# A change to a kernel

A Trainium2 kernel in Tile for eight cores. Each change is traced through the code before it is run; then its result is given, and at the end why.

## The inputs

From the reference program:

~~~python
D_MODEL = 1024
BATCH = 1
SEQ = 256
DEPTH = 2
HEAD_DIM = 64
N_HEADS = D_MODEL // HEAD_DIM
H_FOX = N_HEADS // 4
H_DSA = N_HEADS // 4
H_DIL = N_HEADS // 4
H_MOBA = N_HEADS - H_FOX - H_DSA - H_DIL
IDX_HEADS = 8
IDX_DIM = 32
DSA_TOPK = 256
DIL_PATTERNS = ((128, 1), (512, 4), (2048, 16))
MOBA_BLOCK = 256
MOBA_TOPK = 3
Q_BLOCK = 128
MOBA_Q_BLOCK = 64
D_FF = 4 * D_MODEL
ROPE_THETA = 10000.0
LN_EPS = 1e-5
DEEPNORM_ALPHA = (2.0 * DEPTH) ** 0.25
DEEPNORM_BETA = (8.0 * DEPTH) ** -0.25
ATTN_SCALE = HEAD_DIM ** -0.5
SPLIT_SIZES = (
    H_FOX * HEAD_DIM, H_FOX * HEAD_DIM, H_FOX * HEAD_DIM, H_FOX,
    H_DSA * HEAD_DIM, H_DSA * HEAD_DIM, H_DSA * HEAD_DIM,
    IDX_HEADS * IDX_DIM, IDX_DIM, IDX_HEADS,
    H_DIL * HEAD_DIM, H_DIL * HEAD_DIM, H_DIL * HEAD_DIM,
    H_MOBA * HEAD_DIM, H_MOBA * HEAD_DIM, H_MOBA * HEAD_DIM,
)
D_IN = sum(SPLIT_SIZES)
kernel_name = "hymba_style_fox_dsa_dilated_moba_trunk"
F32 = jnp.float32
def setup_float32(seed: int = 0) -> dict:
    key = jax.random.key(0)
    ks = jax.random.split(key, 11)
    nrm = jax.random.normal
    x = nrm(ks[0], (BATCH, SEQ, D_MODEL), F32)
    w_in = nrm(ks[1], (DEPTH, D_MODEL, D_IN), F32) * D_MODEL ** -0.5
    b_f = 3.0 + 0.5 * nrm(ks[2], (DEPTH, H_FOX), F32)
    w_o = nrm(ks[3], (DEPTH, D_MODEL, D_MODEL), F32) * (D_MODEL ** -0.5 * DEEPNORM_BETA)
    ln1_g = 1.0 + 0.02 * nrm(ks[4], (DEPTH, D_MODEL), F32)
    ln1_b = 0.02 * nrm(ks[5], (DEPTH, D_MODEL), F32)
    w_up = nrm(ks[6], (DEPTH, D_MODEL, D_FF), F32) * D_MODEL ** -0.5
    w_down = nrm(ks[7], (DEPTH, D_FF, D_MODEL), F32) * (D_FF ** -0.5 * DEEPNORM_BETA)
    ln2_g = 1.0 + 0.02 * nrm(ks[8], (DEPTH, D_MODEL), F32)
    ln2_b = 0.02 * nrm(ks[9], (DEPTH, D_MODEL), F32)
    return {"x": x, "w_in": w_in, "b_f": b_f, "w_o": w_o, "ln1_g": ln1_g, "ln1_b": ln1_b,
            "w_up": w_up, "w_down": w_down, "ln2_g": ln2_g, "ln2_b": ln2_b}
def setup_float32(seed=0):
    import zlib
    import numpy as np
    out = dict(_drawn_inputs(seed))
    spreads = {}
    factors = {'b_f': 27.544}
    for name, (base, spread) in spreads.items():
        noise = np.random.default_rng([zlib.crc32(name.encode()), seed]).standard_normal(out[name].shape)
        drawn = base * np.exp(spread * noise) if base else spread * noise
        out[name] = __import__('jax').numpy.asarray(drawn.astype(out[name].dtype))
    for name, factor in factors.items():
        out[name] = (out[name] * factor).astype(out[name].dtype)
    return out
def setup_inputs():
    return {k: jnp.asarray(v).astype(jnp.bfloat16) for k, v in setup_float32(0).items()}
~~~

## The kernel

This version passes the check below.

~~~python
import math
import numpy as np
import ml_dtypes
import concourse.bass as bass
from concourse import mybir
ALL = ("core_a", "core_b", "hbm")
G = [list(range(8))]
BF = mybir.dt.bfloat16
F32 = mybir.dt.float32
ACT = mybir.ActivationFunctionType
ALU = mybir.AluOpType
AX = mybir.AxisListType
NEG = -1.0e30
EPS = 1e-5
ALPHA = 4.0 ** 0.25
T = 256
D = 1024
EARLY = ["IDENT", "REPL", "SELL", "MASKH", "KCS", "SELM"]
EARLY_COLS = [128, 128, 32, 16, 256, 256]
LATE = ["COS", "SIN", "PERM"]
LATE_COLS = [256, 256, 128]
BIAS = ["CAUS", "DHI", "DLO"]
BIAS_COLS = [256, 256, 256]
FP = ["CMASK", "SELF"]
FP_COLS = [128, 128]
OWN = ["COSI", "SINI"]
OWN_COLS = [32, 32]
def _place(names, cols, which):
    out, off = {}, 0
    for n, c in zip(names, cols):
        out[n] = (which, off, off + c)
        off += c
    return out, off
P_EARLY, N_EARLY = _place(EARLY, EARLY_COLS, 0)
P_LATE, N_LATE = _place(LATE, LATE_COLS, 1)
P_FP, N_FP = _place(FP, FP_COLS, 2)
P_OWN, N_OWN = _place(OWN, OWN_COLS, 3)
P_BIAS, N_BIAS = _place(BIAS, BIAS_COLS, 4)
PLACE = {**P_EARLY, **P_LATE, **P_FP, **P_OWN, **P_BIAS}
def input_shard_spec():
    return {
        "w_up": (None, None, ALL),
        "w_down": (None, ALL, None),
    }
def _tables():
    arrs = [np.zeros((8, 128, n), np.float64) for n in (N_EARLY, N_LATE, N_FP, N_OWN, N_BIAS)]
    t = np.arange(T)
    p = np.arange(128)
    inv64 = 10000.0 ** (-np.arange(32) / 32.0)
    inv32 = 10000.0 ** (-np.arange(16) / 16.0)
    for r in range(8):
        kind = r // 2
        def b(n, rows=slice(None)):
            which, lo_, hi_ = PLACE[n]
            return arrs[which][r, rows, lo_:hi_]
        if kind == 0:
            b("COS")[:] = 1.0
        else:
            ang = inv64[p % 32][:, None] * t[None, :]
            b("COS")[:] = np.cos(ang)
            b("SIN")[:] = np.sin(ang) * np.where((p % 64) < 32, 1.0, -1.0)[:, None]
        q, k = (32 * r + p % 32)[:, None], t[None, :]
        causal = k <= q
        cnt = (causal & (q - k <= 128)) * 1 + (causal & ((q - k) % 4 == 0)) + (causal & ((q - k) % 16 == 0))
        dil = np.where(cnt > 0, np.log(np.maximum(cnt, 1)), NEG)
        hi = dil.astype(ml_dtypes.bfloat16).astype(np.float64)
        b("DHI")[:] = hi
        b("DLO")[:] = np.where(dil > -1, dil - hi, 0.0)
        b("CAUS")[:] = np.where(causal, 0.0, NEG)
        b("PERM")[p, (p // 64) * 64 + (p % 64 + 32) % 64] = 1.0
        b("IDENT")[p, p] = 1.0
        b("REPL")[p % 32, p] = 1.0
        b("SELL")[p, p % 32] = 1.0
        for g in range(2):
            b("MASKH")[p, g * 8 + 4 * g + p // 32] = 1.0
        for c in range(2):
            b("SELM")[32 * c + p % 32, 128 * c + p] = 1.0
        e = np.arange(32)
        angk = inv32[e % 16][:, None] * t[None, :]
        b("KCS", slice(0, 32))[:] = np.cos(angk)
        b("KCS", slice(32, 64))[:] = np.sin(angk) * np.where(e < 16, -1.0, 1.0)[:, None]
        rows = np.arange(64)
        kk = (rows // 32)[:, None] * 128 + np.arange(128)[None, :]
        qq = 32 * r + (rows % 32)[:, None]
        b("CMASK", slice(0, 64))[:] = np.where(kk <= qq, -kk * 1e-30, NEG)
        own = 32 * r + np.arange(32)
        ango = own[:, None] * inv32[e % 16][None, :]
        b("COSI", slice(0, 32))[:] = np.cos(ango)
        b("SINI", slice(0, 32))[:] = np.sin(ango) * np.where(e < 16, -1.0, 1.0)[None, :]
        for h in range(4):
            b("SELF")[64 + h, 32 * h:32 * h + 32] = 1.0
    return arrs[0].astype(ml_dtypes.bfloat16), arrs[1].astype(ml_dtypes.bfloat16), \
        arrs[2].astype(np.float32), arrs[3].astype(np.float32), arrs[4].astype(ml_dtypes.bfloat16)
def kernel(tc, ins, outs):
    nc = tc.nc
    tabs = [nc.inline_tensor(a, name=f"tab{i}") for i, a in enumerate(_tables())]
    pid = nc.partition_id()
    x_d = ins["x"].rearrange("a t d -> (a t) d")
    w_in, w_o, w_up, w_dn = ins["w_in"], ins["w_o"], ins["w_up"], ins["w_down"]
    kind = pid // 2
    par = pid % 2
    off_q = kind * 768 + ((kind + 3) // 4) * 4 + (kind // 2) * 296 + par * 128
    with tc.sbuf_pool(name="w", bufs=1) as wp, tc.sbuf_pool(name="act", bufs=1) as ap, \
            tc.sbuf_pool(name="one", bufs=1) as one, tc.psum_pool(name="ps", bufs=7) as pp, \
            tc.psum_pool(name="warm", bufs=1) as pw, \
            tc.manual_schedule(engines={mybir.EngineType.PE, mybir.EngineType.SP, mybir.EngineType.DVE, mybir.EngineType.Activation}):
        def ps(dt=F32):
            return pp.tile([128, 512 if dt == F32 else 1024], dt, tag="ps", name="ps")
        def after(dma, inst):
            if inst is not None:
                tc.add_manual_dep(dma.ins, inst.ins.name,
                                  mybir.DependencyInfo(mybir.DependencyClass.Sync, mybir.DependencyReason.DATA),
                                  reason="load window")
        W = [{}, {}]
        def load_qkv(l, nms, gate=None):
            wl = w_in[l].rearrange("(o p) c -> p o c", p=128)
            for nm in nms:
                W[l][nm] = wp.tile([128, 8, 128], BF, name=f"w{nm}{l}")
                after(nc.sync.dma_start(out=W[l][nm][:], in_=wl[:, :, bass.ds(off_q + "qkv".index(nm) * 256, 128)]), gate)
        def load_proj(l, gate=None):
            d = W[l]
            wl = w_in[l].rearrange("(o p) c -> p o c", p=128)
            d["idx"] = wp.tile([128, 8, 296], BF, name=f"widx{l}")
            d["kif"] = wp.tile([128, 8, 68], BF, name=f"wkif{l}")
            after(nc.sync.dma_start(out=d["idx"][:], in_=wl[:, :, 1540:1836]), gate)
            d["fa"] = wp.tile([128, 8, 4], BF, name=f"wfa{l}")
            if l == 1:
                nc.sync.dma_start(out=d["fa"][:], in_=wl[:, :, 768:772])
            nc.gpsimd.tensor_copy(d["kif"][:, :, 0:32], d["idx"][:, :, 256:288])
            nc.gpsimd.tensor_copy(d["kif"][:, :, 32:48], d["idx"][:, :, 272:288])
            nc.gpsimd.tensor_copy(d["kif"][:, :, 48:64], d["idx"][:, :, 256:272])
            if l == 1:
                join_fa(1)
        def join_fa(l):
            nc.gpsimd.tensor_copy(W[l]["kif"][:, :, 64:68], W[l]["fa"][:])
        def load_mat(l, nm, src, n, c, pieces, gate=None, part=None):
            if nm not in W[l]:
                W[l][nm] = wp.tile([128, n, c], BF, name=f"w{nm}{l}")
            t = W[l][nm]
            src = src.rearrange("(o p) c -> p o c", p=128)
            step = n // pieces
            for i in part if part is not None else range(pieces):
                sl = slice(i * step, (i + 1) * step)
                after(nc.sync.dma_start(out=t[:, sl, :], in_=src[:, sl, :]), gate)
        xown_r = one.tile([32, D], BF, name="xown_r")
        nc.sync.dma_start(out=xown_r[:], in_=x_d[bass.ds(pid * 32, 32), :])
        tb_s = []
        for nm, n, dt_ in (("ce", N_EARLY, BF), ("cl", N_LATE, BF), ("cf", N_FP, F32), ("ci", N_OWN, F32), ("cb", N_BIAS, BF)):
            tb_s.append(one.tile([128, n], dt_, name=nm))
        def load_tab(eng, i, rows=128):
            eng.dma_start(out=tb_s[i][0:rows, :], in_=tabs[i][bass.ds(pid, 1), 0:rows, :].rearrange("a p c -> (a p) c"))
        nc.vector.memset(tb_s[2][:], 0.0)
        load_tab(nc.scalar, 0)
        load_proj(0)
        xrow = one.tile([128, 2, D], BF, name="xrow")
        nc.sync.dma_start(out=xrow[:, 1, :], in_=x_d[128:256, :])
        load_qkv(0, "k")
        load_tab(nc.sync, 1)
        load_qkv(0, "q")
        load_qkv(0, "v")
        load_tab(nc.sync, 4, 32)
        nc.scalar.dma_start(out=xrow[:, 0, :], in_=x_d[0:128, :])
        load_tab(nc.scalar, 3, 32)
        nc.scalar.dma_start(out=W[0]["fa"][:], in_=w_in[0].rearrange("(o p) c -> p o c", p=128)[:, :, 768:772])
        join_fa(0)
        nc.scalar.preload_act_table_set("natural_log_exp_and_others")
        load_tab(nc.scalar, 2, 68)
        H = slice(64, 68)
        bfb = one.tile([128, 2], BF, name="bfb")
        nc.gpsimd.dma_start(out=bfb[H, :], in_=ins["b_f"].rearrange("l c -> c l"))
        vecs = one.tile([64, 128], BF, name="vecs")
        for i, nm in enumerate(("ln1_g", "ln1_b", "ln2_g", "ln2_b")):
            nc.gpsimd.dma_start(out=vecs[16 * i:16 * i + 16, :], in_=ins[nm].rearrange("l (o p) -> (l o) p", p=128))
        load_mat(0, "o", w_o[0], 8, D, 8, part=(4, 5))
        brow = one.tile([64, 2, 256], BF, name="brow")
        for j in range(2):
            nc.gpsimd.dma_start(out=brow[32 * j:32 * j + 32], in_=ins["ln2_b"][1:2, :].rearrange("l (i j d) -> l j i d", i=2, j=2)[:, j].to_broadcast([32, 2, 256]))
        def C(n, rows=slice(None)):
            which, lo, hi = PLACE[n]
            return tb_s[which][rows, lo:hi]
        R32 = slice(0, 32)
        R64 = slice(0, 64)
        ident = C("IDENT")
        onesr = one.tile([128, T], F32, name="onesr")
        nc.vector.memset(onesr[:], 1.0)
        fr = one.tile([128, T], F32, name="fr")
        fl = one.tile([128, T], F32, name="fl")
        fs = one.tile([128, T], F32, name="fs")
        nc.gpsimd.memset(fs[:], 0.0)
        tri = one.tile([128, T], F32, name="tri")
        nc.gpsimd.affine_select(out=tri[:], in_=onesr[:], pattern=[[1, T]], compare_op=ALU.is_ge, fill=0.0,
                                base=0, channel_multiplier=-1)
        qs = []
        for l in range(2):
            qs_l = one.tile([128, 8, 2, 32], BF, name=f"qs{l}")
            nc.gpsimd.memset(qs_l[:], 0.0)
            qs.append(qs_l)
        onesd = one.tile([128, 128], BF, name="onesd")
        nc.gpsimd.memset(onesd[:], 1.0 / D)
        aid = one.tile([128, 128], BF, name="aid")
        nc.gpsimd.tensor_scalar(aid[:], ident, ALPHA, None, ALU.mult)
        filler = one.tile([128, 512], BF, name="filler")
        nc.vector.memset(filler[:], 0.0)
        def warm(n, cols=512):
            wt = pw.tile([128, 512], F32, tag="warm", name="wt")
            mms = [nc.tensor.matmul(wt[:, 0:cols], filler[:, 0:128], filler[:, 0:cols], start=True, stop=True) for _ in range(n)]
            return mms[-1]
        warm(9)
        xo = []
        for i in range(2):
            tp = ps(BF)
            for o in range(4):
                oo = 4 * i + o
                nc.tensor.transpose(tp[:, 32 * o:32 * o + 32], xown_r[:, 128 * oo:128 * oo + 128], ident[0:32, 0:32])
            xo_i = one.tile([128, 4, 32], BF, name=f"xo_in{i}")
            nc.vector.tensor_copy(xo_i[:].rearrange("p o t -> p (o t)"), tp[:, 0:128])
            xo.append(xo_i)
        xT = []
        for i in range(2):
            xT_i = one.tile([128, 8, 4, 32], BF, name=f"xT_in{i}")
            xT.append(xT_i)
        def transpose_x(s):
            for i in range(2):
                tp = ps(BF)
                for o in range(4):
                    oo = 4 * i + o
                    nc.tensor.transpose(tp[:, 128 * o:128 * o + 128], xrow[:, s, 128 * oo:128 * oo + 128], ident)
                dst = xT[i][:, 4 * s:4 * s + 4, :, :].rearrange("p r o t -> p o r t")
                src = tp[:, 0:512].rearrange("p (o r t) -> p o r t", o=4, r=4)
                (nc.vector.tensor_copy if i == 0 else nc.scalar.copy)(dst, src)
        gb = one.tile([128, 4, 2, 8], F32, name="gb")
        gbb = one.tile([128, 2, 8], BF, name="gbb")
        bff = one.tile([128, 2], F32, name="bff")
        nbff = one.tile([128, 2], F32, name="nbff")
        def prep_vectors():
            gbp = ps(BF)
            nc.tensor.transpose(gbp[:, 0:64], vecs[:], ident[0:64, 0:64])
            nc.vector.tensor_copy(gb[:].rearrange("p a l o -> p (a l o)"), gbp[:, 0:64])
            nc.gpsimd.tensor_copy(gbb[:], gb[:, 1])
        stream = [0]
        def exchange(dst, src, **kw):
            stream[0] += 1
            with tc.collective(replica_groups=G, shared_outs=[dst[:]], sems=1, stream=f"s{stream[0]}") as cc:
                (recv,) = cc.sems
                inc = cc.remote_dma_broadcast_einops(dst[:], src[:], remote_sem=recv, **kw)
                cc.wait_inc(recv, inc, acquire=[dst[:]])
        def gather_x(halves, nm):
            out = []
            for i in range(2):
                full = one.tile([128, 8, 4, 32], BF, name=f"{nm}{i}")
                exchange(full, halves[i], repeat="R p o t -> S p R o t")
                out.append(full)
            return out
        def flat(t):
            return t[:].rearrange("p o t -> p (o t)")
        def layer_norm(parts, l, which, nm):
            z = ap.tile([128, 8, 32], BF, name="z")
            sq = ap.tile([128, 8, 32], BF, name="sq")
            for i, (bank, lo, hi) in enumerate(parts):
                src = bank[:, 0:32 * (hi - lo)].rearrange("p (o t) -> p o t", t=32)
                if i == 0:
                    nc.vector.tensor_copy(z[:, lo:hi], src)
                    nc.vector.tensor_tensor(sq[:, lo:hi], z[:, lo:hi], z[:, lo:hi], ALU.mult)
                else:
                    nc.scalar.copy(z[:, lo:hi], src)
                    nc.scalar.activation(sq[:, lo:hi], src, ACT.Square)
            st, st2 = ps(), ps()
            if which == 0:
                warm(1)
            for o in range(8):
                nc.tensor.matmul(st[:, 0:32], onesd[:], z[:, o, :], start=(o == 0), stop=(o == 7))
            for o in range(8):
                mm = nc.tensor.matmul(st2[:, 0:32], onesd[:], sq[:, o, :], start=(o == 0), stop=(o == 7))
            sh = [128, 4, 32]
            ms = ap.tile([128, 32], F32, name="ms")
            m2 = ap.tile([128, 32], F32, name="m2")
            nc.scalar.activation(m2[:], st[:, 0:32], ACT.Square)
            nc.scalar.copy(ms[:], st[:, 0:32])
            var = ap.tile([128, 32], F32, name="var")
            lv = ap.tile([128, 32], F32, name="lv")
            rs = ap.tile([128, 32], F32, name="rs")
            zc, zg, xn, full = [], [], [], []
            fold = which == 0
            last = which == 1 and l == 1
            for i in range(2):
                zc.append(ap.tile(sh, F32, name=f"zc{i}"))
                zg.append(ap.tile(sh, BF if last else F32, name=f"zg{i}"))
                xn.append(one.tile(sh, BF, name=f"{nm}{i}"))
            def center(eng, i):
                eng.tensor_tensor(zc[i][:], z[:, 4 * i:4 * i + 4], ms[:].unsqueeze(1).to_broadcast(sh), ALU.subtract)
            def gain(eng, i):
                gi = gb[:, 2 * which, l, 4 * i:4 * i + 4]
                eng.tensor_tensor(zg[i][:], zc[i][:], gi.unsqueeze(2).to_broadcast(sh), ALU.mult)
            def shift(eng, dst, src, i):
                bi = gb[:, 2 * which + 1, l, 4 * i:4 * i + 4]
                eng.tensor_tensor(dst[:], src[:], bi.unsqueeze(2).to_broadcast(sh), ALU.add)
            center(nc.gpsimd, 1)
            gain(nc.gpsimd, 1)
            nc.vector.scalar_tensor_tensor(var[:], st2[:, 0:32], EPS, m2[:], ALU.add, ALU.subtract)
            center(nc.vector, 0)
            nc.scalar.activation(lv[:], var[:], ACT.Ln)
            gain(nc.vector, 0)
            if last:
                nc.scalar.activation(rs[:], lv[:], ACT.Exp, scale=-0.5)
                rsT = ap.tile([64, 32], F32, name="rsT")
                nc.vector.transpose(rsT[:], rs[R64, :])
                warm(4)
                return zg, rsT
            nc.scalar.activation(rs[:], lv[:], ACT.Exp, scale=-0.5)
            rb_ = rs[:].unsqueeze(1).to_broadcast(sh)
            if fold:
                for i in range(2):
                    nc.vector.tensor_tensor(xn[i][:], zg[i][:], rb_, ALU.mult)
                for i in range(2):
                    full.append(one.tile(sh, BF, name=f"{nm}b{i}"))
                    shift(nc.gpsimd, full[i], xn[i], i)
            else:
                zr = [ap.tile(sh, F32, name=f"zr{i}") for i in range(2)]
                for i in range(2):
                    nc.vector.tensor_tensor(zr[i][:], zg[i][:], rb_, ALU.mult)
                    shift(nc.vector, xn[i], zr[i], i)
            warm(6)
            return xn, full
        o_gate = None
        for l in range(2):
            w = W[l]
            ip, wip = ps(), ps()
            for o in range(8):
                mm = nc.tensor.matmul(ip[0:32, 0:256], xo[o // 4][:, o % 4, :],
                                      w["idx"][:, o, 0:256], start=(o == 0), stop=(o == 7))
                nc.tensor.matmul(wip[0:32, 0:8], xo[o // 4][:, o % 4, :], w["idx"][:, o, 288:296], start=(o == 0), stop=(o == 7))
                fmm = mm if o == 0 else fmm
            if l == 1:
                load_mat(1, "o", w_o[1], 8, D, 8, gate=fmm, part=(4, 5, 6, 7, 0))
                warm(1)
            wi = ap.tile([32, 8], BF, name="wi")
            nc.scalar.copy(wi[:], wip[0:32, 0:8])
            s3 = [32, 8, 32]
            s4 = [32, 8, 2, 16]
            ra = ap.tile(s3, F32, name="ra")
            rb = ap.tile(s4, F32, name="rb")
            qi3 = ip[0:32, 0:256].rearrange("p (h e) -> p h e", h=8)
            qi4 = ip[0:32, 0:256].rearrange("p (h g e) -> p h g e", h=8, g=2)
            if l == 0:
                transpose_x(0)
                transpose_x(1)
            nc.vector.tensor_tensor(ra[:], qi3, C("COSI", R32).unsqueeze(1).to_broadcast(s3), ALU.mult)
            sn = C("SINI", R32).rearrange("p (g e) -> p g e", g=2)
            nc.vector.tensor_tensor(rb[:], qi4[:, :, ::-1, :], sn.unsqueeze(1).to_broadcast(s4), ALU.mult)
            wp_ = ps()
            nc.tensor.matmul(wp_[:, 0:8], C("REPL", R32), wi[:], start=True, stop=True)
            wm = ap.tile([128, 2, 8], F32, name="wm")
            nc.vector.tensor_tensor(wm[:], C("MASKH").rearrange("p (g h) -> p g h", g=2),
                                    wp_[:, 0:8].unsqueeze(1).to_broadcast([128, 2, 8]), ALU.mult)
            qir = ap.tile(s3, BF, name="qir")
            nc.vector.tensor_tensor(qir[:], ra[:], rb[:].rearrange("p h g e -> p h (g e)"), ALU.add)
            wc = ap.tile([128, 2], F32, name="wc")
            nc.vector.tensor_reduce(wc[:], wm[:], AX.X, ALU.add)
            qiT = ap.tile([64, 256], BF, name="qiT")
            nc.vector.transpose(qiT[0:32, :], qir[:].rearrange("p h e -> p (h e)"))
            nc.scalar.copy(qiT[32:64, :], qiT[0:32, :])
            def project(nm, out, part=range(8)):
                mms = [nc.tensor.matmul(out, w[nm][:, o, :], xT[o // 4][:, :, o % 4, :], start=(o == 0), stop=(o == 7)) for o in part]
                return mms[len(mms) // 2]
            kp = ps()
            project("kif", kp[0:68, 0:256])
            kk = ap.tile([64, 256], BF, name="kk")
            nc.vector.tensor_tensor(kk[:], kp[R64, 0:256], C("KCS", R64), ALU.mult)
            Lw = ap.tile([128, 2, 32], BF, name="Lw")
            for g in range(2):
                nc.vector.tensor_scalar(Lw[:, g, :], C("SELL"), wc[:, g:g + 1], None, ALU.mult)
            fn = ap.tile([128, 256], F32, name="fn")
            def rope(nm):
                p_ = ps()
                a1 = ap.tile([128, 256], BF, name=nm + "a1")
                a2 = ap.tile([128, 256], BF, name=nm + "a2")
                def proj(part):
                    project(nm, p_[:, 0:256], part)
                def cos():
                    nc.vector.tensor_tensor(a1[:], p_[:, 0:256], C("COS"), ALU.mult)
                def sin():
                    nc.vector.tensor_tensor(a2[:], p_[:, 0:256], C("SIN"), ALU.mult)
                pb = ap.tile([128, 256], BF, name=nm + "pb")
                def copy():
                    nc.scalar.copy(pb[:], p_[:, 0:256])
                def cos_copy():
                    nc.vector.tensor_tensor(a1[:], pb[:], C("COS"), ALU.mult)
                def sin_copy():
                    nc.vector.tensor_tensor(a2[:], pb[:], C("SIN"), ALU.mult)
                def join():
                    r_ = ps()
                    nc.tensor.matmul(r_[:, 0:256], ident, a1[:], start=True, stop=False)
                    nc.tensor.matmul(r_[:, 0:256], C("PERM"), a2[:], start=False, stop=True)
                    return r_
                return (proj, cos, sin, join) if nm == "k" else (proj, copy, cos_copy, sin_copy, join)
            kown = one.tile([128, 256], BF, name=f"kown{l}")
            kall = one.tile([128, 8, 256], BF, name=f"kall{l}")
            qall = one.tile([128, 8, 2, 32], BF, name=f"qall{l}")
            vown = one.tile([128, 2, 128], BF, name=f"vown{l}")
            vall = one.tile([128, 8, 2, 128], BF, name=f"vall{l}")
            def send_k(rk):
                nc.scalar.copy(kown[:], rk[:, 0:256])
                exchange(kall, kown, repeat="R p k -> S p R k")
            def send_q(rq):
                for j in range(2):
                    hs = slice(64 * j, 64 * j + 64)
                    nc.scalar.mul(qs[l][hs, :, j, :], rq[hs, 0:256].rearrange("p (r t) -> p r t", r=8), 0.125)
                exchange(qall, qs[l], rearrange="R p S j t -> S p R j t")
            vT = ap.tile([128, 256], BF, name="vT")
            def project_v():
                vp = ps()
                return vp, project("v", vp[:, 0:256])
            def send_v(vp):
                nc.scalar.copy(vT[:], vp[:, 0:256])
                vtp = ps(BF)
                for c in range(2):
                    mm = nc.tensor.transpose(vtp[:, 128 * c:128 * c + 128], vT[:, 128 * c:128 * c + 128], ident)
                nc.scalar.copy(vown[:].rearrange("p s e -> p (s e)"), vtp[:, 0:256])
                exchange(vall, vown, repeat="R p c e -> S p R c e")
                return mm
            rel = ap.tile([128, 2, 256], BF, name="rel")
            isps = [ps(), ps()]
            def index_scores():
                for g in range(2):
                    nc.tensor.matmul(isps[g][:, 0:256], qiT[:, 128 * g:128 * g + 128], kk[:], start=True, stop=True)
            def index_relu():
                nc.scalar.activation(rel[:, 0, :], isps[0][:, 0:256], ACT.Relu)
                nc.vector.tensor_scalar(rel[:, 1, :], isps[1][:, 0:256], 0.0, None, ALU.max)
            fe = ap.tile([128, 256], F32, name="fe")
            lfe = ap.tile([128, 2, 128], F32, name="lfe")
            def forget_gate():
                if l == 0:
                    nc.scalar.copy(bff[H, :], bfb[H, :])
                    nc.scalar.mul(nbff[H, :], bfb[H, :], -1.0)
                nc.scalar.activation(fn[H, :], kp[H, 0:256], ACT.Abs, bias=bff[H, l:l + 1])
                nc.scalar.activation(fr[H, :], kp[H, 0:256], ACT.Relu, bias=nbff[H, l:l + 1], scale=-1.0)
            def forget():
                nc.scalar.activation(fe[H, :], fn[H, :], ACT.Exp, scale=-1.0)
                nc.scalar.activation(fl[H, :], fe[H, :], ACT.Ln, bias=1.0)
                nc.gpsimd.tensor_tensor(fs[H, :], fr[H, :], fl[H, :], ALU.add)
            def forget_rows():
                lp = ps()
                for c in range(2):
                    mm = nc.tensor.matmul(lp[:, 128 * c:128 * c + 128], fs[:, 128 * c:128 * c + 128], C("SELF"), start=True, stop=True)
                nc.scalar.copy(lfe[:].rearrange("p c q -> p (c q)"), lp[:, 0:256])
                return mm
            sc = ap.tile([64, 128], F32, name="sc")
            scp = ps()
            def index_sum_mm():
                for c in range(2):
                    for g in range(2):
                        nc.tensor.matmul(scp[32 * c:32 * c + 32, 0:128], Lw[:, g, :], rel[:, g, 128 * c:128 * c + 128],
                                         start=(g == 0), stop=(g == 1))
            def index_sum_add():
                nc.vector.tensor_tensor(sc[:], scp[0:64, 0:128], C("CMASK", R64), ALU.add)
            def index_sum():
                index_sum_mm()
                index_sum_add()
            top = ap.tile([64, 64], F32, name="top")
            wk = ap.tile([64, 128], F32, name="wk")
            def top_max(i):
                nc.vector.max(top[:, 8 * i:8 * i + 8], (sc if i == 0 else wk)[:])
            def top_drop(i):
                nc.vector.match_replace(wk[:], top[:, 8 * i:8 * i + 8], (sc if i == 0 else wk)[:], -3.0e38)
            def top_rounds(lo, hi):
                for i in range(lo, hi):
                    top_max(i)
                    top_drop(i)
            msk = ap.tile([64, 128], BF, name="msk")
            def threshold(steps):
                tb = ap.tile([64, 64], F32, name="tb")
                nc.vector.tensor_copy(tb[0:32, :], top[32:64, ::-1])
                steps[0]()
                nc.vector.tensor_copy(tb[32:64, :], top[0:32, ::-1])
                steps[1]()
                tm = ap.tile([64, 64], F32, name="tm")
                nc.vector.tensor_tensor(tm[:], top[:], tb[:], ALU.max)
                steps[2]()
                thr = ap.tile([64, 1], F32, name="thr")
                nc.vector.tensor_reduce(thr[:], tm[:], AX.X, ALU.min)
                nc.vector.tensor_scalar(msk[:], sc[:], thr[:, 0:1], NEG, ALU.is_lt, ALU.mult)
                steps[3]()
            S = {}
            def biases():
                for kd in (2, 3, 1, 0):
                    bank = ps()
                    S[kd] = bank[:, 0:256]
                    nc.tensor.matmul(S[kd], C("REPL", R32), C("DHI" if kd == 2 else "CAUS", R32), start=True, stop=False, skip_group_check=True)
                    if kd == 2:
                        nc.tensor.matmul(S[kd], C("REPL", R32), C("DLO", R32), start=False, stop=False, skip_group_check=True)
            lo4, hi4 = range(4), range(4, 8)
            kproj, kcos, ksin, kjoin = rope("k")
            qproj, qcopy, qcos, qsin, qjoin = rope("q")
            if l == 0:
                kproj(lo4)
                index_scores()
                index_relu()
                kproj(hi4)
                index_sum_mm()
                kcos()
                index_sum_add()
                ksin()
                forget_gate()
                forget()
                qproj(lo4)
                rk = kjoin()
                qproj(hi4)
                send_k(rk)
                qcopy()
                top_max(0)
                top_drop(0)
                top_max(1)
                top_drop(1)
                qcos()
                top_max(2)
                qsin()
                top_drop(2)
                vp, pmm = project_v()
                send_q(qjoin())
                fmm = forget_rows()
                biases()
                vmm = send_v(vp)
                top_rounds(3, 6)
                prep_vectors()
            else:
                kproj(range(6))
                index_scores()
                index_relu()
                kproj(range(6, 8))
                qproj(range(2))
                index_sum_mm()
                kcos()
                index_sum_add()
                ksin()
                forget_gate()
                forget()
                qproj(range(2, 6))
                rk = kjoin()
                qproj(range(6, 8))
                send_k(rk)
                qcopy()
                top_max(0)
                top_drop(0)
                top_max(1)
                top_drop(1)
                qcos()
                top_max(2)
                qsin()
                top_drop(2)
                vp, pmm = project_v()
                send_q(qjoin())
                fmm = forget_rows()
                biases()
                vmm = send_v(vp)
                top_rounds(3, 5)
            if l == 0:
                load_mat(0, "o", w_o[0], 8, D, 8, gate=pmm, part=(6,))
                load_mat(0, "o", w_o[0], 8, D, 8, gate=fmm, part=(7,))
                load_mat(0, "o", w_o[0], 8, D, 8, gate=vmm, part=(0, 1, 2, 3))
            for kd in (2, 3, 0, 1):
                if kd == 0:
                    nc.tensor.matmul(S[0], lfe[:, 0, :], tri[:], start=False, stop=False, skip_group_check=True)
                    nc.tensor.matmul(S[0][:, 128:256], lfe[:, 1, :], tri[:, 0:128], start=False, stop=False, skip_group_check=True)
                for i in range(2):
                    r = 2 * kd + i
                    mm = nc.tensor.matmul(S[kd][64 * i:64 * i + 64, :], qall[:, r].rearrange("p j t -> p (j t)"), kall[:, r, :],
                                          start=False, stop=(kd != 1), skip_group_check=True)
                    if kd == 2 and i == 0:
                        smm = mm
            if l == 1:
                load_mat(1, "o", w_o[1], 8, D, 8, gate=smm, part=(1, 2, 3))
            load_mat(l, "up", w_up[l], 8, 512, 2, gate=smm)
            load_mat(l, "dn", w_dn[l], 4, D, 4, gate=smm, part=(0,))
            warm(2 + l)
            nms, pes, sms, ris, pns, pTs, tps = {}, {}, {}, {}, {}, {}, {}
            for kd in range(4):
                nms[kd] = ap.tile([128, 1], F32, name=f"nm{kd}")
                pes[kd] = ap.tile([128, 256], BF, name=f"pe{kd}")
                sms[kd] = ap.tile([128, 1], F32, name=f"sm{kd}")
                ris[kd] = ap.tile([128, 1], F32, name=f"ri{kd}")
                pns[kd] = ap.tile([128, 256], BF, name=f"pn{kd}")
                pTs[kd] = ap.tile([128, 2, 128], BF, name=f"pT{kd}")
            def row_max(kd):
                nc.vector.tensor_reduce(nms[kd][:], S[kd], AX.X, ALU.max, negate=True)
                nc.scalar.activation(pes[kd][:], S[kd], ACT.Exp, bias=nms[kd][:], accum_out=sms[kd][:])
            def invert(kd):
                nc.vector.reciprocal(ris[kd][:], sms[kd][:])
            def normalize(kd):
                nc.vector.tensor_scalar(pns[kd][:], pes[kd][:], ris[kd][:], None, ALU.mult)
            def transpose_p(kd):
                tps[kd] = ps(BF)
                for c in range(2):
                    nc.tensor.transpose(tps[kd][:, 128 * c:128 * c + 128], pns[kd][:, 128 * c:128 * c + 128], ident)
            def evac_p(kd):
                copy = nc.vector.tensor_copy if kd < 2 else nc.scalar.copy
                copy(pTs[kd][:].rearrange("p c q -> p (c q)"), tps[kd][:, 0:256])
            def values(kd, out, first):
                for i in range(2):
                    for j in range(2):
                        hs = slice(64 * j, 64 * j + 64)
                        for c in range(2):
                            nc.tensor.matmul(out[hs, 32 * (first + i):32 * (first + i) + 32], vall[:, 2 * kd + i, c, hs],
                                             pTs[kd][:, c, 32 * (2 * i + j):32 * (2 * i + j) + 32],
                                             start=(c == 0), stop=(c == 1), skip_group_check=True)
            oT = ap.tile([128, 8, 32], BF, name="oT")
            def mask_scores():
                for c in range(2):
                    nc.tensor.matmul(S[1][:, 128 * c:128 * c + 128], C("SELM", R64)[:, 128 * c:128 * c + 128], msk[:],
                                     start=False, stop=(c == 1), skip_group_check=True)
            if l == 1:
                top_rounds(5, 6)
            top_max(6)
            if l == 0:
                top_drop(6)
                row_max(2)
                top_max(7)
                row_max(3)
            else:
                row_max(2)
                top_drop(6)
                row_max(3)
                top_max(7)
            invert(2)
            op2, op3 = ps(), ps()
            def after_merge():
                invert(3)
                normalize(2)
            threshold([lambda: None, lambda: None, after_merge, lambda: None])
            transpose_p(2)
            evac_p(2)
            row_max(0)
            normalize(3)
            mask_scores()
            values(2, op2, 0)
            transpose_p(3)
            row_max(1)
            evac_p(3)
            nc.vector.tensor_copy(oT[:, 0:2].rearrange("p r t -> p (r t)"), op2[:, 0:64])
            invert(0)
            normalize(0)
            banks = [ps(), ps()]
            for i in range(2):
                nc.tensor.matmul(banks[i][:, 0:128], aid[:], flat(xo[i]), start=True, stop=False, skip_group_check=True)
            warm(1, 256)
            def out_proj(i, slots):
                for s, r in slots:
                    for o in range(4):
                        oo = 4 * i + o
                        nc.tensor.matmul(banks[i][:, 32 * o:32 * o + 32], w["o"][:, r, 128 * oo:128 * oo + 128], oT[:, s, :],
                                         start=False, stop=(s == 7), skip_group_check=True)
            slots = ((0, 4), (1, 5), (2, 6), (3, 7), (4, 0), (5, 1))
            out_proj(0, slots[:2])
            pns[1] = pes[1]
            transpose_p(1)
            transpose_p(0)
            nc.vector.reciprocal(ris[1][:], sms[1][:])
            evac_p(1)
            evac_p(0)
            out_proj(1, slots[:2])
            values(3, op3, 0)
            nc.vector.tensor_copy(oT[:, 2:4].rearrange("p r t -> p (r t)"), op3[:, 0:64])
            dg = ap.tile([128, 128], F32, name="dg")
            nc.scalar.activation(dg[:], ident, ACT.Copy, scale=ris[1][:])
            rbp = ps()
            dv = dg[:].rearrange("p (i j q) -> p i j q", i=2, j=2)
            for j in range(2):
                nc.tensor.matmul(rbp[64 * j:64 * j + 64, 0:64], onesr[:, 0:64], dv[:, :, j, :], start=True, stop=True)
            rb1 = ap.tile([128, 64], F32, name="rb1")
            nc.scalar.copy(rb1[:], rbp[:, 0:64])
            opd = ps()
            values(1, opd, 0)
            op0 = ps()
            values(0, op0, 0)
            nc.scalar.copy(oT[:, 4:6].rearrange("p r t -> p (r t)"), op0[:, 0:64])
            nc.vector.tensor_tensor(oT[:, 6:8].rearrange("p r t -> p (r t)"), opd[:, 0:64], rb1[:], ALU.mult)
            for i in range(2):
                out_proj(i, slots[2:4])
            for i in range(2):
                out_proj(i, slots[4:])
            for i in range(2):
                out_proj(i, ((6, 2), (7, 3)))
            xs1, xo1 = layer_norm([(banks[0], 0, 4), (banks[1], 4, 8)], l, 0, f"xo1_{l}")
            cp = ps()
            for ft in range(4):
                for o in range(8):
                    nc.tensor.matmul(cp[:, ft:ft + 1], w["up"][:, o, 128 * ft:128 * ft + 128], gbb[:, l, o:o + 1],
                                     start=(o == 0), stop=(o == 7), skip_group_check=True)
            cu = ap.tile([128, 4], F32, name="cu")
            x1T = gather_x(xs1, f"x1T{l}")
            nc.scalar.copy(cu[:], cp[:, 0:4])
            wm_ = warm(2)
            load_mat(l, "dn", w_dn[l], 4, D, 4, gate=wm_, part=(1, 2, 3))
            if l == 1:
                bcol = one.tile([64, 2, 256], BF, name="bcol")
                nc.vector.tensor_copy(bcol[:], brow[:])
            if l == 0:
                load_proj(1)
                load_qkv(1, "k")
            hT = one.tile([128, 4, 256], BF, name=f"hT{l}")
            ups = [ps() for _ in range(4)]
            for i in range(2):
                for ft in range(4):
                    for o in range(4):
                        mm = nc.tensor.matmul(ups[ft][:, 0:256], w["up"][:, 4 * i + o, 128 * ft:128 * ft + 128], x1T[i][:, :, o, :],
                                              start=(i == 0 and o == 0), stop=(i == 1 and o == 3))
            for ft in range(4):
                rl = ap.tile([128, 256], F32, name="rl", bufs=2)
                nc.scalar.activation(rl[:], ups[ft][:, 0:256], ACT.Relu, bias=cu[:, ft:ft + 1])
                nc.vector.scalar_tensor_tensor(hT[:, ft, :], ups[ft][:, 0:256], cu[:, ft:ft + 1], rl[:], ALU.add, ALU.mult)
            yR = []
            pieces = ((0, 4), (4, 6), (6, 8))
            for lo, hi in pieces:
                n = hi - lo
                yS = one.tile([128, 8, n, 32], BF, name=f"yS{lo}{l}")
                dps = [ps() for _ in range(n)]
                for fp in range(2):
                    for j in range(n):
                        o = lo + j
                        for ft in (2 * fp, 2 * fp + 1):
                            mm = nc.tensor.matmul(dps[j][:, 0:256], w["dn"][:, ft, 128 * o:128 * o + 128], hT[:, ft, :],
                                             start=(ft == 0), stop=(ft == 3))
                for j in range(n):
                    dst = yS[:, :, j, :]
                    src = dps[j][:, 0:256].rearrange("p (s t) -> p s t", s=8)
                    if j % 2 == 1:
                        nc.scalar.copy(dst, src)
                    else:
                        nc.vector.tensor_copy(dst, src)
                yR_h = one.tile([128, 8, n, 32], BF, name=f"yR{lo}{l}")
                exchange(yR_h, yS, rearrange="R p S o t -> S p R o t")
                yR.append(yR_h)
            banks = [ps() for _ in pieces]
            for i, (lo, hi) in enumerate(pieces):
                xr = xo1[lo // 4][:, lo % 4:lo % 4 + hi - lo]
                nc.tensor.matmul(banks[i][:, 0:32 * (hi - lo)], aid[:], xr.rearrange("p o t -> p (o t)"), start=True, stop=False)
            for i, (lo, hi) in enumerate(pieces):
                if i != 1:
                    wm_ = warm(2)
                    if l == 0 and i == 0:
                        load_qkv(1, "qv", gate=wm_)
                for r in range(8):
                    nc.tensor.matmul(banks[i][:, 0:32 * (hi - lo)], ident, yR[i][:, r].rearrange("p o t -> p (o t)"), start=False, stop=(r == 7))
            xo, mm = layer_norm([(banks[i], lo, hi) for i, (lo, hi) in enumerate(pieces)], l, 1, f"xo2_{l}")
            if l == 0:
                xT = gather_x(xo, "xT1_")
        tpf, fins = [], []
        for i in range(2):
            tp = ps(BF)
            for o in range(4):
                j = o // 2
                nc.tensor.transpose(tp[32 * j:32 * j + 32, 128 * (o % 2):128 * (o % 2) + 128], xo[i][:, o, :], ident)
            tpf.append(tp)
            fin = one.tile([64, 256], BF, name=f"fin{i}")
            nc.vector.scalar_tensor_tensor(fin[:], tpf[i][0:64, 0:256], mm[:, 0:1], bcol[:, i, :], ALU.mult, ALU.add)
            fins.append(fin)
        dst = outs[0].rearrange("a (r t) (i j d) -> i j t (a r) d", t=32, i=2, j=2)
        for i in range(2):
            fin = fins[i]
            fall = one.tile([64, 8, 256], BF, name=f"fall{i}")
            exchange(fall, fin, repeat="R p d -> S p R d")
            for j in range(2):
                eng = nc.sync if j == 0 else nc.scalar
                eng.dma_start(out=dst[i, j], in_=fall[32 * j:32 * j + 32])
~~~

## The check

Each version is built for the chip and then run in the instruction-level simulator with its race detector on. The run must end, and the outputs must be finite and agree with the reference within bounds. A version can fail by a data race, a semaphore race, a deadlock, NaN or inf, wrong values, a read of memory that it has not written, or a refusal by the build. The simulator fills memory that was never written with NaN and refuses most reads of bytes that still belong to an earlier tile. Tile gives a tile its slot at its first write; tiles of one tag take their slots in the order in which the code first writes them, while other ready work may be reordered; a deadlock over slots is found when the kernel is built.

## Change 1, to the kernel above

~~~diff
--- before.py
+++ after.py
@@ -17,8 +17,8 @@
 D = 1024
 EARLY = ["IDENT", "REPL", "SELL", "MASKH", "KCS", "SELM"]
 EARLY_COLS = [128, 128, 32, 16, 256, 256]
-LATE = ["COS", "SIN", "PERM"]
-LATE_COLS = [256, 256, 128]
+LATE = ["COS", "SIN", "PERM", "KCSO"]
+LATE_COLS = [256, 256, 128, 32]
 BIAS = ["CAUS", "DHI", "DLO"]
 BIAS_COLS = [256, 256, 256]
 FP = ["CMASK", "SELF"]
@@ -84,9 +84,11 @@
         qq = 32 * r + (rows % 32)[:, None]
         b("CMASK", slice(0, 64))[:] = np.where(kk <= qq, -kk * 1e-30, NEG)
         own = 32 * r + np.arange(32)
+        b("KCSO", slice(0, 64))[:] = b("KCS", slice(0, 64))[:, own]
         ango = own[:, None] * inv32[e % 16][None, :]
-        b("COSI", slice(0, 32))[:] = np.cos(ango)
-        b("SINI", slice(0, 32))[:] = np.sin(ango) * np.where(e < 16, -1.0, 1.0)[None, :]
+        for h in range(2):
+            b("COSI", slice(32 * h, 32 * h + 32))[:] = np.cos(ango)
+            b("SINI", slice(32 * h, 32 * h + 32))[:] = np.sin(ango) * np.where(e < 16, -1.0, 1.0)[None, :]
         for h in range(4):
             b("SELF")[64 + h, 32 * h:32 * h + 32] = 1.0
     return arrs[0].astype(ml_dtypes.bfloat16), arrs[1].astype(ml_dtypes.bfloat16), \
@@ -160,7 +162,7 @@
         load_qkv(0, "v")
         load_tab(nc.sync, 4, 32)
         nc.scalar.dma_start(out=xrow[:, 0, :], in_=x_d[0:128, :])
-        load_tab(nc.scalar, 3, 32)
+        load_tab(nc.scalar, 3, 64)
         nc.scalar.dma_start(out=W[0]["fa"][:], in_=w_in[0].rearrange("(o p) c -> p o c", p=128)[:, :, 768:772])
         join_fa(0)
         nc.scalar.preload_act_table_set("natural_log_exp_and_others")
@@ -325,57 +327,82 @@
         for l in range(2):
             w = W[l]
             ip, wip = ps(), ps()
-            for o in range(8):
-                mm = nc.tensor.matmul(ip[0:32, 0:256], xo[o // 4][:, o % 4, :],
-                                      w["idx"][:, o, 0:256], start=(o == 0), stop=(o == 7))
-                nc.tensor.matmul(wip[0:32, 0:8], xo[o // 4][:, o % 4, :], w["idx"][:, o, 288:296], start=(o == 0), stop=(o == 7))
-                fmm = mm if o == 0 else fmm
-            if l == 1:
-                load_mat(1, "o", w_o[1], 8, D, 8, gate=fmm, part=(4, 5, 6, 7, 0))
+            P = 32 * (l + 1)
+            kkx = None
+            if l == 0:
+                for o in range(8):
+                    nc.tensor.matmul(ip[0:32, 0:256], xo[o // 4][:, o % 4, :], w["idx"][:, o, 0:256], start=(o == 0), stop=(o == 7))
+                    nc.tensor.matmul(wip[0:32, 0:8], xo[o // 4][:, o % 4, :], w["idx"][:, o, 288:296], start=(o == 0), stop=(o == 7))
+            else:
+                kio = ps()
+                kko = one.tile([68, 64], BF, name="kko")
+                kkx = one.tile([68, 8, 64], BF, name="kkx")
+                nc.gpsimd.memset(kko[:], 0.0)
+                for h in range(2):
+                    for o in range(4 * h, 4 * h + 4):
+                        xo_o = xo[h][:, o % 4, :]
+                        nc.tensor.matmul(kio[0:68, 0:32], w["kif"][:, o, :], xo_o, start=(o == 0), stop=(o == 7))
+                    for o in range(4 * h, 4 * h + 4):
+                        mm = nc.tensor.matmul(ip[0:64, 0:256], xo[h][:, o % 4, :].unsqueeze(1).to_broadcast([128, 2, 32]),
+                                              w["idx"][:, o, 0:256], start=(o == 0), stop=(o == 7))
+                nc.vector.tensor_tensor(kko[0:64, 0:32], kio[0:64, 0:32], C("KCSO", R64), ALU.mult)
+                nc.scalar.copy(kko[H, :].bitcast(F32), kio[H, 0:32])
+                exchange(kkx, kko, repeat="R p t -> S p R t")
+                for o in range(8):
+                    nc.tensor.matmul(wip[0:32, 0:8], xo[o // 4][:, o % 4, :], w["idx"][:, o, 288:296], start=(o == 0), stop=(o == 7))
                 warm(1)
             wi = ap.tile([32, 8], BF, name="wi")
             nc.scalar.copy(wi[:], wip[0:32, 0:8])
-            s3 = [32, 8, 32]
-            s4 = [32, 8, 2, 16]
-            ra = ap.tile(s3, F32, name="ra")
-            rb = ap.tile(s4, F32, name="rb")
-            qi3 = ip[0:32, 0:256].rearrange("p (h e) -> p h e", h=8)
-            qi4 = ip[0:32, 0:256].rearrange("p (h g e) -> p h g e", h=8, g=2)
+            s3 = [P, 8, 32]
+            s4 = [P, 8, 2, 16]
+            ra = ap.tile(s3, F32, name=f"ra{l}")
+            rb = ap.tile(s4, F32, name=f"rb{l}")
+            qi3 = ip[0:P, 0:256].rearrange("p (h e) -> p h e", h=8)
+            qi4 = ip[0:P, 0:256].rearrange("p (h g e) -> p h g e", h=8, g=2)
             if l == 0:
                 transpose_x(0)
                 transpose_x(1)
-            nc.vector.tensor_tensor(ra[:], qi3, C("COSI", R32).unsqueeze(1).to_broadcast(s3), ALU.mult)
-            sn = C("SINI", R32).rearrange("p (g e) -> p g e", g=2)
+            nc.vector.tensor_tensor(ra[:], qi3, C("COSI", slice(0, P)).unsqueeze(1).to_broadcast(s3), ALU.mult)
+            sn = C("SINI", slice(0, P)).rearrange("p (g e) -> p g e", g=2)
             nc.vector.tensor_tensor(rb[:], qi4[:, :, ::-1, :], sn.unsqueeze(1).to_broadcast(s4), ALU.mult)
             wp_ = ps()
             nc.tensor.matmul(wp_[:, 0:8], C("REPL", R32), wi[:], start=True, stop=True)
             wm = ap.tile([128, 2, 8], F32, name="wm")
             nc.vector.tensor_tensor(wm[:], C("MASKH").rearrange("p (g h) -> p g h", g=2),
                                     wp_[:, 0:8].unsqueeze(1).to_broadcast([128, 2, 8]), ALU.mult)
-            qir = ap.tile(s3, BF, name="qir")
+            qir = ap.tile(s3, BF, name=f"qir{l}")
             nc.vector.tensor_tensor(qir[:], ra[:], rb[:].rearrange("p h g e -> p h (g e)"), ALU.add)
             wc = ap.tile([128, 2], F32, name="wc")
             nc.vector.tensor_reduce(wc[:], wm[:], AX.X, ALU.add)
             qiT = ap.tile([64, 256], BF, name="qiT")
-            nc.vector.transpose(qiT[0:32, :], qir[:].rearrange("p h e -> p (h e)"))
-            nc.scalar.copy(qiT[32:64, :], qiT[0:32, :])
+            nc.vector.transpose(qiT[0:P, :], qir[:].rearrange("p h e -> p (h e)"))
+            if l == 0:
+                nc.scalar.copy(qiT[32:64, :], qiT[0:32, :])
             def project(nm, out, part=range(8)):
                 mms = [nc.tensor.matmul(out, w[nm][:, o, :], xT[o // 4][:, :, o % 4, :], start=(o == 0), stop=(o == 7)) for o in part]
                 return mms[len(mms) // 2]
-            kp = ps()
-            project("kif", kp[0:68, 0:256])
-            kk = ap.tile([64, 256], BF, name="kk")
-            nc.vector.tensor_tensor(kk[:], kp[R64, 0:256], C("KCS", R64), ALU.mult)
+            if l == 0:
+                kp = ps()
+                project("kif", kp[0:68, 0:256])
+                kk_t = ap.tile([64, 256], BF, name="kk")
+                nc.vector.tensor_tensor(kk_t[:], kp[R64, 0:256], C("KCS", R64), ALU.mult)
+                kk, zf = kk_t[:], kp[H, 0:256]
+            else:
+                kk = kkx[R64, :, 0:32]
+                zf = kkx[H].bitcast(F32)
             Lw = ap.tile([128, 2, 32], BF, name="Lw")
             for g in range(2):
-                nc.vector.tensor_scalar(Lw[:, g, :], C("SELL"), wc[:, g:g + 1], None, ALU.mult)
+                if l == 0:
+                    nc.vector.tensor_scalar(Lw[:, g, :], C("SELL"), wc[:, g:g + 1], None, ALU.mult)
+                else:
+                    nc.scalar.activation(Lw[:, g, :], C("SELL"), ACT.Copy, scale=wc[:, g:g + 1])
             fn = ap.tile([128, 256], F32, name="fn")
             def rope(nm):
                 p_ = ps()
                 a1 = ap.tile([128, 256], BF, name=nm + "a1")
                 a2 = ap.tile([128, 256], BF, name=nm + "a2")
                 def proj(part):
-                    project(nm, p_[:, 0:256], part)
+                    return project(nm, p_[:, 0:256], part)
                 def cos():
                     nc.vector.tensor_tensor(a1[:], p_[:, 0:256], C("COS"), ALU.mult)
                 def sin():
@@ -422,7 +449,7 @@
             isps = [ps(), ps()]
             def index_scores():
                 for g in range(2):
-                    nc.tensor.matmul(isps[g][:, 0:256], qiT[:, 128 * g:128 * g + 128], kk[:], start=True, stop=True)
+                    nc.tensor.matmul(isps[g][:, 0:256], qiT[:, 128 * g:128 * g + 128], kk, start=True, stop=True)
             def index_relu():
                 nc.scalar.activation(rel[:, 0, :], isps[0][:, 0:256], ACT.Relu)
                 nc.vector.tensor_scalar(rel[:, 1, :], isps[1][:, 0:256], 0.0, None, ALU.max)
@@ -432,8 +459,9 @@
                 if l == 0:
                     nc.scalar.copy(bff[H, :], bfb[H, :])
                     nc.scalar.mul(nbff[H, :], bfb[H, :], -1.0)
-                nc.scalar.activation(fn[H, :], kp[H, 0:256], ACT.Abs, bias=bff[H, l:l + 1])
-                nc.scalar.activation(fr[H, :], kp[H, 0:256], ACT.Relu, bias=nbff[H, l:l + 1], scale=-1.0)
+                d3 = (lambda t: t[H, :].rearrange("p (r t) -> p r t", r=8)) if l else (lambda t: t[H, :])
+                nc.scalar.activation(d3(fn), zf, ACT.Abs, bias=bff[H, l:l + 1])
+                nc.scalar.activation(d3(fr), zf, ACT.Relu, bias=nbff[H, l:l + 1], scale=-1.0)
             def forget():
                 nc.scalar.activation(fe[H, :], fn[H, :], ACT.Exp, scale=-1.0)
                 nc.scalar.activation(fl[H, :], fe[H, :], ACT.Ln, bias=1.0)
@@ -523,21 +551,21 @@
                 top_rounds(3, 6)
                 prep_vectors()
             else:
-                kproj(range(6))
+                lm = kproj(lo4)
+                load_mat(1, "o", w_o[1], 8, D, 8, gate=lm, part=(4, 5, 6, 7))
+                kproj(hi4)
                 index_scores()
+                kcos()
                 index_relu()
-                kproj(range(6, 8))
-                qproj(range(2))
+                qproj(lo4)
                 index_sum_mm()
-                kcos()
+                ksin()
                 index_sum_add()
-                ksin()
+                rk = kjoin()
+                qproj(hi4)
+                send_k(rk)
                 forget_gate()
                 forget()
-                qproj(range(2, 6))
-                rk = kjoin()
-                qproj(range(6, 8))
-                send_k(rk)
                 qcopy()
                 top_max(0)
                 top_drop(0)
@@ -568,7 +596,7 @@
                     if kd == 2 and i == 0:
                         smm = mm
             if l == 1:
-                load_mat(1, "o", w_o[1], 8, D, 8, gate=smm, part=(1, 2, 3))
+                load_mat(1, "o", w_o[1], 8, D, 8, gate=smm, part=(0, 1, 2, 3))
             load_mat(l, "up", w_up[l], 8, 512, 2, gate=smm)
             load_mat(l, "dn", w_dn[l], 4, D, 4, gate=smm, part=(0,))
             warm(2 + l)
~~~

### Trace

1. The hunks in order.
- LATE gains "KCSO" (32 columns), so table 1 goes from 640 to 672 bf16 columns.
- `_tables` fills KCSO rows 0..63, and COSI and SINI get rows 32..63.
- `load_tab(nc.scalar, 3, 64)` replaces 32 rows.
- Layer 1's index projection is restructured: a new bank `kio`, new tiles `kko` [68,64] and `kkx` [68,8,64], a new exchange, and `ip` on 64 partitions.
- `ra`, `rb` and `qir` are named per layer with P partitions, and `qiT` is transposed over P rows.
- `kp` exists only in layer 0; in layer 1 `kk` and `zf` are views of `kkx`.
- Layer 1's `Lw` moves to the Scalar engine, and `proj` returns its matmul.
- `index_scores` and `forget_gate` read the views.
- Layer 1's order of work and the gates of the `o` loads change.

2. Tables. `own` is 32r..32r+31. `b("KCSO", slice(0, 64))[:] = b("KCS", slice(0, 64))[:, own]` comes after both KCS writes of the same trip. For r=7 the columns are 224..255, inside 256. Offsets in table 1 are COS 0, SIN 256, PERM 512, KCSO 640..672, and N_LATE is computed from the list. `load_tab(nc.sync, 1)` loads all 128 rows, so KCSO's 64 rows exist before use.

3. Are COSI and SINI rows 32..63 written before layer 1 reads `C("COSI", slice(0, P))` with P=64? The loop h=0,1 fills both row blocks, and the load now takes 64 rows of a [128,64] tile. The same tile carries the dependency, so the read is covered.

4. `ip` in layer 1. The stationary operand is `xo[h][:, o % 4, :].unsqueeze(1).to_broadcast([128, 2, 32])`: 64 columns, column c being token c%32. The output is `ip[0:64, 0:256]`. A step of 0 in a free dimension is an ordinary element step; dim 0 is still the partition. The Trainium skill's SBUF page states that partitions come from dim 0 and later dims are element steps, stationary operands included, so the hardware form is sound. Whether the builder accepts three dims for a stationary operand is not shown by a printed line; moving operands of three dims are used in `project`. This remains a small risk.

5. Accumulation groups. With h=0, `kio` takes o=0..3, then `ip` takes o=0..3; h=1 takes 4..7 of each. `start` is at o=0 and `stop` at o=7 for both, so the groups are open at once. Would one start clear the other's bits? The Trainium skill's PSUM page limits the clearing to the bank holding the output; `ps()` gives each a full 2 KiB tile, so `kio`, `ip` and `wip` lie in different banks. No partial sum is lost.

6. `kko`. A Pool memset writes [68,64] zero. Then DVE writes rows 0..63, columns 0..31, from `kio[0:64, 0:32]` times KCSO [64,32]. ACT writes `kko[H, :].bitcast(F32)`: 64 bf16 = 128 bytes = 32 floats, matching `kio[H, 0:32]`. Columns 32..63 of rows 0..63 stay zero from the memset. All bytes are written before the send; the overlapping writes share one tile, so Tile orders them. Neither reading engine is Pool, so PSUM access is legal.

7. The exchange. Source [68,64], destination [68,8,64], pattern `R p t -> S p R t`, the same form as `kown`'s. Is `kkx` touched by anyone before remote writes arrive? It is a uniquely named tile in the bufs=1 pool, first used here, with its own stream name. The reads follow `acquire=[dst[:]]`. The partition count of 68 is new (others are 128 or 64). A restriction inside the collective helper is not printed.

8. `kk = kkx[R64, :, 0:32]`: the moving operand [64,8,32] has 256 columns, column 32r+t being token 32r+t. The old `kk` column order came from `xT` [r,t], the same tokens. KCSO on core r holds the factors of exactly those tokens. `kif` rows 0..31 pair with cosine and 32..63 (swapped halves) with signed sine, as before.

9. `qiT`. `nc.vector.transpose(qiT[0:64, :], qir...)` works in 32×32 blocks. Do blocks stay in place? `rsT` is already made from `rs[R64, :]` as [64,32] from [64,32], which is only possible blockwise in place. So rows 32..63 hold the transposes of qir rows 32..63, the duplicate query block, equal to what the removed copy supplied. Layer 0 keeps the copy.

10. `zf = kkx[H].bitcast(F32)` is [4,8,32] floats; `d3` reshapes `fn` and `fr` rows to [4,8,32]. Bias is [4,1] at the same partitions. The gate values stay fp32 through the exchange, so the large `b_f` meets no new rounding. `kp` is not touched in layer 1, as `zf` was bound instead.

11. Slots of tag "ps" (7) in layer 1, by first write: `kio`, `ip`, `wip`, `wp_`, k `p_`, isps0, isps1 fill seven. The eighth, q `p_`, needs one of them released, such as `kio`: its readers are the `kko` writes, both ahead of the sends. `scp` can take `ip`'s or `wip`'s slot, and `ip`'s readers `ra` and `rb` precede `kcos` on DVE. The kjoin bank can take another of `wip`, `wp_`; `wp_` is read by `wm`, also early. Then `vp` has further slots from k `p_`, the isps and `scp`, all read by `ksin`, `index_relu` and `index_sum_add`, before anything that needs `vp`. No reader waits on a later write.

12. Engine orders. PE: kproj, index_scores, qproj(lo4), index_sum_mm, kjoin. DVE: kcos, relu half, ksin, sum add. ACT: `Lw`, relu half, `kown` copy, forget. `index_sum_mm` needs `Lw` and `rel`, which precede it; `kjoin` needs ksin, after the relu half whose input PE issued earlier. ACT's `kown` copy needs kjoin only. No loop forms, also across cores, as all issue `kkx` before k. qproj covers 0..3 and 4..7, kproj likewise, with start and stop intact.

13. `Lw` on ACT as `ACT.Copy` with `scale=wc` matches `dg`'s form. The `o` pieces: 4..7 at `lm`, 0..3 at `smm`; all eight are loaded once. `fmm` is reassigned by `forget_rows()` before its use in layer 0. `proj` now returns the value that `lm` needs.

14. Space. Growth is about 1024+128 for the exchange tiles, 2304 for second copies of `ra`, `rb`, `qir`, and 64 for the table: near 3.5 KB. A rough sum (weights 89.6 KB, persistent tiles near 90 KB, `act` near 20 KB) is about 200 KB against about 213 KB usable, so it should fit.

15. The riskiest new access is the float view of `kkx` rows 64..67, closed by the matching `kko[H, :].bitcast(F32)` write and the exchange's acquire. The remaining doubts are builder checks on the three-dim stationary operand and on 68 partitions in the broadcast. No printed line makes either fail, so a pass is forecast.

Verdict before the run: it passes the check (chance of passing: 77 in 100).

### Result

The version was refused by the build.

~~~text
AssertionError: matmul: the stationary operand (lhsT) lowers to [[128, 128], [0, 2], [1, 32]], which must be a [K, M] pattern with exactly one free dimension (got 3 dims including the partition dim); slice or rearrange lhsT so its free dims merge (the compiler back end: "RHS AP can only have one free dimension")
~~~

## Trying a fix

The message refuses a stationary operand lowered to [[128, 128], [0, 2], [1, 32]]. That is layer 1's `xo[h][:, o % 4, :].unsqueeze(1).to_broadcast([128, 2, 32])` for `ip[0:64, 0:256]`: steps 0 and 1 cannot merge into one free dimension. A repair can store the 64 columns contiguously. `xrow` is idle after layer 0's `transpose_x`, so DVE can write both copies there at no space cost. Space needs this: counting each tag gives about 214.9 KB per partition, against about 208 KiB. The per-layer `ra`, `rb`, `qir` names cost 2,304 bytes of it and likely hide an allocation refusal. Tiles of 64 partitions under one name, sliced to `P`, bring the sum near 212.6 KB. The other printed stationary operands have one free dimension.

~~~diff
--- before.py
+++ after.py
@@ -340,9 +340,12 @@
                 nc.gpsimd.memset(kko[:], 0.0)
                 for h in range(2):
+                    nc.vector.tensor_copy(xrow[:, h, 0:256].rearrange("p (o j t) -> p o j t", o=4, j=2),
+                                          xo[h][:].unsqueeze(2).to_broadcast([128, 4, 2, 32]))
+                for h in range(2):
                     for o in range(4 * h, 4 * h + 4):
                         xo_o = xo[h][:, o % 4, :]
                         nc.tensor.matmul(kio[0:68, 0:32], w["kif"][:, o, :], xo_o, start=(o == 0), stop=(o == 7))
                     for o in range(4 * h, 4 * h + 4):
-                        mm = nc.tensor.matmul(ip[0:64, 0:256], xo[h][:, o % 4, :].unsqueeze(1).to_broadcast([128, 2, 32]),
+                        mm = nc.tensor.matmul(ip[0:64, 0:256], xrow[:, h, 64 * (o % 4):64 * (o % 4) + 64],
                                               w["idx"][:, o, 0:256], start=(o == 0), stop=(o == 7))
                 nc.vector.tensor_tensor(kko[0:64, 0:32], kio[0:64, 0:32], C("KCSO", R64), ALU.mult)
@@ -356,6 +359,6 @@
             s3 = [P, 8, 32]
             s4 = [P, 8, 2, 16]
-            ra = ap.tile(s3, F32, name=f"ra{l}")
-            rb = ap.tile(s4, F32, name=f"rb{l}")
+            ra = ap.tile([64, 8, 32], F32, name="ra")[0:P]
+            rb = ap.tile([64, 8, 2, 16], F32, name="rb")[0:P]
             qi3 = ip[0:P, 0:256].rearrange("p (h e) -> p h e", h=8)
             qi4 = ip[0:P, 0:256].rearrange("p (h g e) -> p h g e", h=8, g=2)
@@ -371,5 +374,5 @@
             nc.vector.tensor_tensor(wm[:], C("MASKH").rearrange("p (g h) -> p g h", g=2),
                                     wp_[:, 0:8].unsqueeze(1).to_broadcast([128, 2, 8]), ALU.mult)
-            qir = ap.tile(s3, BF, name=f"qir{l}")
+            qir = ap.tile([64, 8, 32], BF, name="qir")[0:P]
             nc.vector.tensor_tensor(qir[:], ra[:], rb[:].rearrange("p h g e -> p h (g e)"), ALU.add)
             wc = ap.tile([128, 2], F32, name="wc")
~~~

Each stationary slice of `xrow` is now 64 adjacent columns, with token c % 32 in column c, so the operand has one free dimension. Tile orders the DVE writes after layer 0's transposes and before the new matmuls. The space sum leaves only a few hundred bytes, so an allocation refusal remains possible. The 68-partition exchange and its float views have not yet been run, and they are the other open risks. A pass is more likely than not. Chance of passing: 72 in 100.

The patched version produced NaN or inf.

~~~text
concourse.bass_interp.WorkerFailure: Worker process crashed during simulation: 1 (exit code 1), 6 (exit code 1)
Worker 1 raised bass_rust.NonfiniteError: kko_978 has 1 nan elements, 0.022977941176470586%
(The other workers' errors are in this exception's `raised`, and on stderr.)
~~~

### A second try, on top of the first

The first fault is gone: the version built and ran, and a fault it hid now shows. One NaN at 0.02298% is one of 4352 elements, the 68 × 64 bf16 elements of `kko`. `kko[H, :].bitcast(F32)` stores 128 floats in bf16 pairs. The exchange reads the tile as bf16, so each float's low 16 mantissa bits become an element; about one pattern in 256 has all exponent bits set, which is a NaN or inf. The floats themselves are likely finite. A repair can declare the payload in the dtype its gate rows hold. `kko` and `kkx` become F32 with 32 columns, of the same byte size; rows 0..63 travel as floats and DVE rounds them to bf16 in the existing `kk` slot. Both float views go.

~~~diff
--- before.py
+++ after.py
@@ -336,6 +336,6 @@
             else:
                 kio = ps()
-                kko = one.tile([68, 64], BF, name="kko")
-                kkx = one.tile([68, 8, 64], BF, name="kkx")
+                kko = one.tile([68, 32], F32, name="kko")
+                kkx = one.tile([68, 8, 32], F32, name="kkx")
                 nc.gpsimd.memset(kko[:], 0.0)
                 for h in range(2):
@@ -350,5 +350,5 @@
                                               w["idx"][:, o, 0:256], start=(o == 0), stop=(o == 7))
                 nc.vector.tensor_tensor(kko[0:64, 0:32], kio[0:64, 0:32], C("KCSO", R64), ALU.mult)
-                nc.scalar.copy(kko[H, :].bitcast(F32), kio[H, 0:32])
+                nc.scalar.copy(kko[H, :], kio[H, 0:32])
                 exchange(kkx, kko, repeat="R p t -> S p R t")
                 for o in range(8):
@@ -392,6 +392,7 @@
                 kk, zf = kk_t[:], kp[H, 0:256]
             else:
-                kk = kkx[R64, :, 0:32]
-                zf = kkx[H].bitcast(F32)
+                kk_t = ap.tile([64, 256], BF, name="kk")
+                nc.vector.tensor_copy(kk_t[:].rearrange("p (r t) -> p r t", r=8), kkx[R64])
+                kk, zf = kk_t[:], kkx[H]
             Lw = ap.tile([128, 2, 32], BF, name="Lw")
             for g in range(2):
~~~

No float is read as bf16 any more, so the false NaN has no source, and the products get one rounding to bf16 as before. Space is unchanged: both tiles keep their bytes and the `kk` slot exists from layer 0. The DVE copy waits for `kkx`, whose sends depend only on earlier work, so no loop forms. What remains is a value error or a race later in layer 1 that the early stop hid. Chance of passing: 85 in 100.

The patched version passed the check.

The run confirms that the storage copy in `xrow` and the F32 payload together clear both faults; it was not run on a chip. The patch cures the fault for the check. It gives up sending the index keys in bf16 and adds DVE copies that the matmuls wait for. For the gate rows the second try moves the same bytes, finite floats before and after; there it only stops the simulator from reading them as bf16. A new tile of 1,024 bytes could hold the query copies instead, if it fits, which no run shows. "Space needs this" is unproven: no run tested the `ra`, `rb`, `qir` lines alone.

## Why change 1 failed

The deciding rule comes from the build's message: a stationary operand is a [K, M] pattern with exactly one free dimension. Before the change each stationary operand was a plain slice or merged into one, as `qall[:, r].rearrange("p j t -> p (j t)")` does; patterns such as `xT[o // 4][:, :, o % 4, :]` stood on the moving side.

The second rule shows in the first try's run: the simulator tests a tile's elements in the dtype in which they are read. A float split into two bf16 elements exposes its low mantissa bits as a number, although the float is finite. Two finite bf16 values read as one float raise no such problem, since the upper one supplies the exponent. Before the change the gate values stayed in the PSUM bank `kp` as floats, and no exchange carried them.

On a chip. The build refuses this version, so no program exists and nothing reaches a chip.

The trace in hindsight. Step 4 went wrong. It found the operand, then wrote that "the hardware form is sound", resting on a page about partitions, which does not bear on how many free dimensions a stationary operand may have. It left builder acceptance as "a small risk", and step 15 forecast a pass. The printed code gave a warning: the stationary operands that passed have one free dimension, while several occur on the moving side.

Steps 6, 10 and 15 missed the second fault. They matched the byte counts of the float view and relied on the acquire, but did not ask in which dtype the exchange itself reads `kko`. Step 15 named this view as the riskiest access and then called it closed.

Step 14's total is too low: its 89.6 KB of weights is right, but the persistent tiles come to about 94.6 KB and the `act` tiles to about 30.7 KB, so the sum is near 214.9 KB. Against about 213 KB usable that leaves no margin, so "it should fit" is not supported, and no run shows whether separate copies of `ra`, `rb` and `qir` fit. The patched version shares them.

To carry over. When a change broadcasts or reshapes a matmul's stationary operand, lower it to [step, count] pairs and check that its free dimensions merge into one; several free dimensions on moving operands elsewhere are no evidence for it. When a tile carries two dtypes, ask in which dtype each reader, an exchange included, takes its elements.
